# A change to a kernel

A Trainium2 kernel in Tile. Each change is traced through the code before it is run; then its result is given, and at the end why.

## The inputs

From the reference program:

~~~python
D_MODEL = 1024
BATCH = 1
SEQ = 256
DEPTH = 2
CHUNK = 64
SSD_HEAD_DIM = 64
SSD_WIDTH = D_MODEL // 2
SSD_HEADS = SSD_WIDTH // SSD_HEAD_DIM
SSD_GROUPS = 2
SSD_HPG = SSD_HEADS // SSD_GROUPS
SSD_STATE = 64
SSD_CONV = 4
SSD_XBC = SSD_WIDTH + 2 * SSD_GROUPS * SSD_STATE
RWKV_HEAD_DIM = 64
RWKV_WIDTH = D_MODEL // 4
RWKV_HEADS = RWKV_WIDTH // RWKV_HEAD_DIM
RWKV_DECAY_RANK = 32
RWKV_ICLR_RANK = 32
RWKV_GATE_RANK = 64
RWKV_SPLITS = [RWKV_WIDTH, RWKV_WIDTH, RWKV_WIDTH, RWKV_DECAY_RANK, RWKV_ICLR_RANK, RWKV_GATE_RANK]
RWKV_IN = sum(RWKV_SPLITS)
RWKV_GN_EPS = 64e-5
GLA_VALUE_DIM = 64
GLA_WIDTH = D_MODEL // 4
GLA_HEADS = GLA_WIDTH // GLA_VALUE_DIM
GLA_KEY_DIM = GLA_VALUE_DIM // 2
GLA_QK_WIDTH = GLA_HEADS * GLA_KEY_DIM
GLA_GATE_RANK = 16
GLA_GATE_TEMP = 16.0
MIX_WIDTH = SSD_WIDTH + RWKV_WIDTH + GLA_WIDTH
IN_SPLITS = [SSD_WIDTH, SSD_XBC, SSD_HEADS, RWKV_IN, GLA_QK_WIDTH, GLA_QK_WIDTH, GLA_WIDTH, GLA_WIDTH, GLA_GATE_RANK]
N_GROUPS = 4
~~~

The reference program's inputs, by name, type and shape:

~~~text
x: float32 [1, 256, 1024]
ln_in_g: float32 [1024]
ln_in_b: float32 [1024]
w_in: float32 [2, 1024, 2968]
ssd_conv_w: float32 [2, 4, 768]
ssd_conv_b: float32 [2, 768]
ssd_dt_bias: float32 [2, 8]
ssd_a_log: float32 [2, 8]
ssd_d: float32 [2, 8]
ssd_norm_g: float32 [2, 512]
rwkv_mu: float32 [2, 896]
rwkv_w0: float32 [2, 256]
rwkv_w2: float32 [2, 32, 256]
rwkv_a0: float32 [2, 256]
rwkv_a2: float32 [2, 32, 256]
rwkv_g2: float32 [2, 64, 256]
rwkv_k_k: float32 [2, 256]
rwkv_k_a: float32 [2, 256]
rwkv_r_k: float32 [2, 4, 64]
rwkv_ln_g: float32 [2, 256]
rwkv_ln_b: float32 [2, 256]
gla_w_a2: float32 [2, 16, 128]
gla_b_a: float32 [2, 128]
gla_norm_g: float32 [2, 256]
w_out: float32 [2, 1024, 1024]
ln1_g: float32 [2, 1024]
ln1_b: float32 [2, 1024]
moe_w_rg: float32 [2, 1024, 4]
moe_b_rg: float32 [2, 4]
moe_w_re: float32 [2, 1024, 32]
moe_b_re: float32 [2, 32]
moe_w_gate: float32 [2, 32, 1024, 512]
moe_w_up: float32 [2, 32, 1024, 512]
moe_w_down: float32 [2, 32, 512, 1024]
ln2_g: float32 [2, 1024]
ln2_b: float32 [2, 1024]
~~~

## The kernel

This version passes the check below. Parts that the changes do not touch are left out, as marked.

~~~python
import math
from contextlib import ExitStack, nullcontext
import concourse.bass as bass
import concourse.tile as tile
from concourse import mybir
from concourse.bass import ds
from concourse._compat import with_exitstack
F32 = mybir.dt.float32
F32R = mybir.dt.float32r
I32 = mybir.dt.int32
AF = mybir.ActivationFunctionType
OP = mybir.AluOpType
AX = mybir.AxisListType
L, T, D = 2, 256, 1024
N_IN = 2968
NE, FF = 32, 512
CAP = 32
QE = 4
NR = 5
NX = 3
NH = 10
PB = dict(r=3, d=3, s=2)
WB = dict(x=1, r=27, d=9, s=7, sh=4)
PRI = ("r", "side", "s", "g", "d")
LS = 2
GO = 0
CAP_R = 2.5
KW = 0.7
DL = 4
NA = 3
GR = 2
KINDS = ("R", "R", "X", "X", "R", "rrrr", "rrrr", "rrrr", "R", "rrrd", "H", "H", "R", "H", "H", "H", "ddds",
         "X", "rrrr", "rrrr", "rrrr")
ISSUE = 17
HH = 2
CN = 1
ZT = "r"
ZZ = "r"
COLS = dict(r=(1288, 256), v=(1800, 256), bc=(1024, 256), x0=(512, 256), x1=(768, 256), gg=(2696, 256), z0=(0, 256),
            z1=(256, 256), gk=(2312, 128), gv=(2440, 256))
ORDER = ("r", "v", "bc", "x0", "x1", "gk", "gv", "gg", "z0", "z1")
OUTS = (0, 1, 2, 3)
RS0 = 2
RES = 1
PR = 0
XG = (0, 1, 2)
LX = 1
WE = 1
SP = 2
FIRST = "lrq"
FT = "ddds"
FRONT = 1
SMB = 1
LNEXP = "natural_log_exp_and_others"
SUBV = 2
SV = 4
QO = (1, 0, 0, 1)
ALPHA = math.sqrt(2.0)
CDEC = math.exp(-0.5)
PP = {}
_o = 0
for _n, _c in [("cw", 24), ("cb", 6), ("sng", 4), ("mu", 7), ("w0", 2), ("a0", 2), ("kk", 2),
               ("ka", 2), ("rk", 2), ("lng", 2), ("lnb", 2), ("ba", 1), ("gng", 2), ("D", 4),
               ("g1", 8), ("b1", 8), ("gx", 8), ("bx", 8)]:
    PP[_n] = _o
    _o += _c
NPP = _o
CC = {}
_o = 0
for _n, _c in [("ident", 128), ("eps", 6), ("sel", 8), ("ones", 128), ("strict", 128), ("blk", 128),
               ("iota", 64), ("big", 72), ("sel16", 8)]:
    CC[_n] = _o
    _o += _c
NCC = _o
for _n, _c in [("m384", 384), ("neg", 128), ("lev", 192), ("half", 2), ("cen", 128), ("rmask", 128), ("pad", 62)]:
    CC[_n] = _o
    _o += _c
NCM = _o
NC0 = 142
@with_exitstack
def hybrid_trunk(ctx, tc, x, w_in, w_sm, pp, sw, rows, w_r, lnv, cst, w_out,
                 w_gate, w_up, w_down, out, dbg=None, stages=None):
    nc = tc.nc
    const = ctx.enter_context(tc.tile_pool(name="const", bufs=1))
    ring = ctx.enter_context(tc.tile_pool(name="ring", bufs=NR))
    hring = ctx.enter_context(tc.tile_pool(name="hring", bufs=NH))
    wk = ctx.enter_context(tc.tile_pool(name="wk", bufs=1))
    sm = ctx.enter_context(tc.tile_pool(name="sm", bufs=SMB))
    psp = ctx.enter_context(tc.tile_pool(name="psp", bufs=8, space=bass.MemoryType.PSUM))
    def shaped(t, shape):
        n = 1
        for s in shape:
            n *= s
        v = t[:, 0:n]
        if len(shape) == 2:
            v = v.rearrange("p (a b) -> p a b", a=shape[0])
        elif len(shape) == 3:
            v = v.rearrange("p (a b c) -> p a b c", a=shape[0], b=shape[1])
        elif len(shape) == 4:
            v = v.rearrange("p (a b c d) -> p a b c d", a=shape[0], b=shape[1], c=shape[2])
        return v
    cur = ["x"]
    def ps(*shape, tag=None):
        t = tag or cur[0]
        t = "r" if t == "x" else t
        return shaped(psp.tile([128, 512], F32, tag="ps_" + t, name="ps", bufs=PB[t]), shape)
    def w512(*shape, name="w", tag=None):
        t = tag or cur[0]
        return shaped(wk.tile([128, 512], F32, tag="w_" + t, name=name, bufs=WB[t]), shape)
    def w256(*shape, name="w", tag=None):
        t = (tag or cur[0]) + "h"
        return shaped(wk.tile([128, 264], F32, tag="w_" + t, name=name, bufs=WB[t]), shape)
    def wide(name):
        return ring.tile([128, 2048], F32, tag="xs", name=name, bufs=NX)
    def quarters_of(v):
        return [[v[:, (2 * t + n) * 512:(2 * t + n + 1) * 512] for n in range(2)] for t in range(2)]
    def quarters(name, tag=None):
        return [[w512(512, name=name, tag=tag) for n in range(2)] for t in range(2)]
    def small(n, name, bufs=None, dt=F32):
        return sm.tile([128, n], dt, tag=name, name=name, bufs=bufs)
# ... lines 121 to 123 left out
    def chain_t(i):
        if last_t[0] is not None:
            after(i, last_t[0])
        last_t[0] = i
    def act(out, in_, func, **kw):
        i = nc.scalar.activation(out, in_, func, **kw)
        if func in tabs:
            chain_t(i)
        return i
    def tables(name):
        chain_t(nc.scalar.preload_act_table_set(name))
    def after(a, b):
        tc.add_manual_dep(a.ins, b.ins.name, mybir.DependencyInfo(mybir.DependencyClass.NoSync,
                                                                  mybir.DependencyReason.DATA), reason="order")
    V = nc.vector
    G = nc.gpsimd
    class Line:
        def __init__(self, eng):
            self.eng, self.last = eng, None
        def __getattr__(self, name):
            def issue(*a, **k):
                return self.put(getattr(self.eng, name)(*a, **k))
            return issue
        def put(self, i):
            if self.last is not None:
                after(i, self.last)
            self.last = i
            return i
    Q = dict(P=Line(nc.tensor), A=Line(nc.scalar), V=Line(V), G=Line(G))
    flat = lambda a: a.rearrange("p a b -> p (a b)")
    def dump(name, ap):
        if dbg and name in dbg:
            nc.sync.dma_start(out=dbg[name], in_=ap)
    def dump_h(name, h):
        if dbg and name in dbg:
            for t in range(2):
                for n in range(2):
                    nc.sync.dma_start(out=dbg[name][:, t, n * 512:(n + 1) * 512], in_=h[t][n])
    xin = quarters_of(wide("h"))
    for t in range(2):
        for n in range(2):
            nc.sync.dma_start(out=xin[t][n], in_=x[0, t * 128:(t + 1) * 128, n * 512:(n + 1) * 512])
    C = const.tile([128, NCC], F32, name="C")
    P = const.tile([128, L, NPP], F32, name="P")
    ROWS = const.tile([128, L, 52], F32, name="ROWS")
# ... lines 169 to 190 left out
    def c(name, n=None, off=0):
        o = CC[name] + off
        return C[:, o:o + n]
# ... lines 194 to 198 left out
    HS = [slice(0, 64), slice(64, 128)]
    def p_(l, name, i=0, n=1):
        o = PP[name] + i
        return P[:, l, o:o + n]
    GB = const.tile([128, L, 2, 8], F32, name="GB")
    SEL = const.tile([64, 8], F32, name="SEL")
    IDR = const.tile([128, 128], F32, name="IDR")
    half, scaled, normed, powed = {}, [None], [None], [None]
    def stats(h, t, n):
        if t not in half:
            half[t] = small(2 * 6, "bst%d" % t).rearrange("p (c s) -> p c s", c=2), set()
        half[t][1].add(n)
        i = V.bn_stats(out=half[t][0][:, n, :], in_=h[t][n])
        if t and scaled[0] is not None:
            after(i, scaled[0])
    def norm_stats(h, t):
        for n in range(2):
            if t not in half or n not in half[t][1]:
                stats(h, t, n)
        stv = half.pop(t)[0]
        mv = small(2, "bmv%d" % t)
        rs = small(3, "brs%d" % t)
        V.bn_aggr(out=mv, in_=flat(stv))
        i = V.tensor_scalar(rs[:, 0:1], mv[:, 1:2], 1e-5, None, op0=OP.add)
        scaled[0] = i
        powed[0] = G.tensor_tensor(out=rs[:, 1:2], in0=rs[:, 0:1], in1=mhalf, op=OP.pow)
        return mv[:, 0:1], rs[:, 1:2], rs[:, 2:3]
    def normalize(h, dst, t, st=None):
        mean, rstd, nm = st or norm_stats(h, t)
        i = V.scalar_tensor_tensor(nm, mean, -1.0, rstd, op0=OP.mult, op1=OP.mult)
        normed[0] = V.tensor_scalar(dst[t][0], h[t][0], mean, rstd, op0=OP.subtract, op1=OP.mult)
        if st and t == 0:
            after(i, scaled[0])
            after(normed[0], scaled[0])
        act(dst[t][1], h[t][1], AF.Identity, scale=rstd, bias=nm)
    DP = const.tile([128, L, 41], F32, name="DP")
    def setup():
        G.tensor_copy(out=IDR.bitcast(F32R), in_=ident)
        for l in range(L):
            G.tensor_scalar(DP[:, l, 0:7], p_(l, "mu", 0, 7), -1.0, 1.0, op0=OP.mult, op1=OP.add)
            G.tensor_scalar(DP[:, l, 7:11], p_(l, "w0", 0, 4), 0.5, None, op0=OP.mult)
            G.tensor_scalar(DP[:, l, 11:13], p_(l, "ka", 0, 2), 0.5, None, op0=OP.mult)
            for o, n, k in ((15, "D", 4), (19, "sng", 4), (23, "gng", 2)):
                G.tensor_scalar(DP[:, l, o:o + k], p_(l, n, 0, k), 0.5, None, op0=OP.mult)
            G.tensor_scalar(DP[:, l, 25:41], p_(l, "g1", 0, 16), ALPHA, None, op0=OP.mult)
            G.tensor_scalar(DP[:, l, 13:15], p_(l, "ka", 0, 2), -0.5, 1.0, op0=OP.mult, op1=OP.add)
    last_x = [None, None]
    rows_gb = []
    def transposed(src, h, g, b, between):
        pt = [ps(2, 256, tag="rrrs"[kq]) for kq in range(4)]
        st = [norm_stats(src, t) for t in range(2)]
        for t in range(2):
            normalize(src, h, t, st[t])
            for k in range(8):
                nc.tensor.transpose(pt[k // 2][:, k % 2, t * 128:(t + 1) * 128],
                                    h[t][k // 4][:, (k % 4) * 128:(k % 4 + 1) * 128], ident)
        o = [w512(2, 256, name="xT", tag="r") for kq in range(4)]
        hi, lo = ([v[:, kq * 512:(kq + 1) * 512].rearrange("p (a b) -> p a b", a=2) for kq in range(4)]
                  for v in (wide("xh"), wide("xl")))
        def evac(kq):
            for a in range(2):
                k = kq * 2 + a
                if kq % 2:
                    V.tensor_scalar(o[kq][:, a], pt[kq][:, a], g[:, k:k + 1], b[:, k:k + 1], op0=OP.mult, op1=OP.add)
                else:
                    act(o[kq][:, a], pt[kq][:, a], AF.Identity, scale=g[:, k:k + 1], bias=b[:, k:k + 1])
        def parts(kq):
            if kq % 2:
                last_x[kq // 2] = act(hi[kq].bitcast(F32R), o[kq], AF.Copy)
            else:
                V.tensor_copy(out=hi[kq].bitcast(F32R), in_=o[kq])
            (G if kq in XG else V).tensor_tensor(out=lo[kq].bitcast(F32R), in0=o[kq], in1=hi[kq], op=OP.subtract)
        for kq in (0, 2):
            evac(kq)
            evac(kq + 1)
            parts(kq)
            parts(kq + 1)
        between()
        return [(hi[k // 2][:, k % 2].bitcast(F32R), lo[k // 2][:, k % 2].bitcast(F32R), o[k // 2][:, k % 2]) for k in range(8)]
    def affine(h, gi):
        for n in range(2):
            for i, op in ((0, OP.mult), (1, OP.add)):
                r = w512(512, name="lnv", tag="d")
                nc.scalar.dma_start(out=r, in_=bass.AP(tensor=lnv.tensor, offset=lnv.offset + (gi + i) * D + n * 512,
                                                       ap=[[0, 128], [1, 512]]))
                for t in range(2):
                    G.tensor_tensor(out=h[t][n], in0=h[t][n], in1=r, op=op)
                yield
    def bcast_rows():
        r, w = w512(512, name="lnr", tag="s"), wide("lnv")
        for n in range(2):
            for i in range(2):
                q = 32 * (2 * n + i)
                nc.gpsimd.dma_start(out=r[q:q + 1], in_=bass.AP(
                    tensor=lnv.tensor, offset=lnv.offset + (4 * L + i) * D + n * 512, ap=[[512, 1], [1, 512]]))
        for n in range(2):
            rows_gb.append([w[:, (2 * n + i) * 512:(2 * n + i + 1) * 512] for i in range(2)])
            for i in range(2):
                q = 32 * (2 * n + i)
                p = ps(512, tag="r")
                mm(p, lhsT=ones[q:q + 1], rhs=r[q:q + 1])
                act(rows_gb[n][i], p, AF.Copy)
    def finish(h, rows):
        st = [norm_stats(h, t) for t in range(2)]
        o = quarters_of(wide("h"))
        def scaled_(t, n):
            return V.scalar_tensor_tensor(o[t][n], h[t][n], st[t][0], rows[n][0], op0=OP.subtract, op1=OP.mult)
        def store(t, n):
            (nc.scalar if QO[2 * t + n] else nc.sync).dma_start(out=out[0, t * 128:(t + 1) * 128, n * 512:(n + 1) * 512], in_=o[t][n])
        def shifted(t, n, eng):
            i = eng.scalar_tensor_tensor(o[t][n], o[t][n], st[t][1], rows[n][1], op0=OP.mult, op1=OP.add)
            store(t, n)
            return i
        mean, rstd, nm = st[0]
        i = V.scalar_tensor_tensor(nm, mean, -1.0, rstd, op0=OP.mult, op1=OP.mult)
        j = scaled_(0, 0)
        after(j, i)
        after(j, scaled[0])
        act(o[0][1], h[0][1], AF.Identity, scale=rstd, bias=nm)
        after(G.tensor_tensor(out=o[0][1], in0=o[0][1], in1=rows[1][0], op=OP.mult), powed[0])
        i = shifted(0, 0, V)
        after(scaled_(1, 1), i)
        G.tensor_tensor(out=o[0][1], in0=o[0][1], in1=rows[1][1], op=OP.add)
        store(0, 1)
        scaled_(1, 0)
        shifted(1, 1, V)
        shifted(1, 0, V)
    def slot():
        return ring.tile([128, 2048], F32, tag="w", name="wslot")
    nsub = [0]
    last = [None]
    def split(w, eng=None):
        n = w.shape[1:]
        hi = shaped(hring.tile([128, 1024], F32, tag="wh", name="whi"), n)
        i = act(hi.bitcast(F32R), w, AF.Copy)
        if last[0] is not None:
            after(i, last[0])
        last[0] = i
        nsub[0] += 1
        if eng is None:
            eng = G if nsub[0] % SUBV == 0 and nsub[0] > SV else V
        lo = shaped(hring.tile([128, 1024], F32, tag="wh", name="wlo"), n)
        i = eng.tensor_tensor(out=lo.bitcast(F32R), in0=w, in1=hi, op=OP.subtract)
        if eng is V and normed[0] is not None:
            after(i, normed[0])
        return hi.bitcast(F32R), lo.bitcast(F32R)
    def mm3(out, lhs, rhs, start, stop):
        return (mm(out, lhsT=lhs[0], rhs=rhs[0], start=start, stop=False),
                mm(out, lhsT=lhs[0], rhs=rhs[1], start=False, stop=False),
                mm(out, lhsT=lhs[1], rhs=rhs[0], start=False, stop=stop))
    def load_in(l, c0, n):
        v = slot()[:, 0:8 * n]
        nc.sync.dma_start(out=v.rearrange("p (k c) -> p k c", k=8),
                          in_=w_in[l, :, c0:c0 + n].rearrange("(k p) c -> p k c", p=128))
        return v, n
    def blocks(l):
        r = []
        for q in range(NE // QE):
            es = range(QE * q, QE * q + QE)
            r += [w[l, e, i * 512:(i + 1) * 512, :] for w in (w_gate, w_up) for i in range(2) for e in es]
            r += [w_down[l, e, i * 256:(i + 1) * 256, :] for i in range(2) for e in es]
        return r
    order = [None]
    def fetch(out, in_):
        i = nc.sync.dma_start(out=out, in_=in_)
        if order[0]:
            if order[0] is not True:
                after(i, order[0])
            order[0] = i
    def load_rows(src, kind):
        k, n = src.shape[0] // 128, src.shape[1]
        src = src.rearrange("(p k) c -> p (k c)", p=128)
        if kind in "RX":
            v = slot() if kind == "R" else wide("wwide")
            fetch(v, src)
            return [v[:, j * 512:(j + 1) * 512] for j in range(4)]
        if kind == "H":
            r = []
            for i in range(2):
                v = hring.tile([128, 1024], F32, tag="wh", name="whalf")
                fetch(v, src[:, i * 1024:(i + 1) * 1024])
                r += [v[:, 0:512], v[:, 512:1024]]
            return r
        r = []
        for j in range(4):
            v = w512(512, name="wq", tag=kind[j])
            fetch(v, src[:, j * 512:(j + 1) * 512])
            r.append(v)
        return r
    class Weights:
        def __init__(self, l):
            self.w, self.wp, self.k = {}, {}, {}
            nsub[0] = 0
            for i, (n, o, k) in enumerate([("lrq", 2056, 256), ("k", 1544, 256)] + [(n, *COLS[n]) for n in ORDER]):
                v, k = load_in(l, o, k)
                self.w[n] = v.rearrange("p (k c) -> p k c", k=8)
                constants(l, i, self.k)
            for i in OUTS:
                v = slot().rearrange("p (k c) -> p k c", k=2)
                nc.sync.dma_start(out=v, in_=w_out[l, i * 256:(i + 1) * 256, :].rearrange("(k p) c -> p k c", p=128))
                self.w[i] = v
            self.order = [(n, m) for n in self.w for m in range(1 if n == "gk" else 2)]
        def ahead(self, n, eng=None):
            while self.order and len(self.wp) < n:
                n_, m = self.order.pop(0)
                w = self.w[n_]
                self.wp[n_, m] = split(w[:, m] if isinstance(n_, int) else w[:, m * 4:(m + 1) * 4] if n_ == "gv"
                                       else w[:, :, m * 128:(m + 1) * 128], eng)
        def parts(self, nm, m):
            while (nm, m) not in self.wp:
                self.ahead(len(self.wp) + 1)
            r = self.wp.pop((nm, m))
            self.ahead(NA)
            return r
    def mixer(l, h, xT, gi, W, WR):
        clock, blocked = [0.0], set()
        class Shared(dict):
            def __setitem__(self, k, v):
                dict.__setitem__(self, k, v)
                at[k] = clock[0] + DL
                blocked.clear()
        at = {}
        sh = Shared()
        SW = W.k["sw"]
        m384, tri, neg = W.k[0][:, 0:384], W.k[0][:, 0:128], W.k[0][:, 384:512]
        cen, rmask = W.k[1][:, 194:322], W.k[1][:, 322:450]
        QD = [w512(4, 4, 32, name="QD", tag="r") for b in range(2)]
        for b in range(2):
            G.memset(QD[b], 0.0)
        def proj(nm, nm_=2):
            p = ps(2, 256)
            for m in range(nm_):
                wp = W.parts(nm, m)
                if nm == FIRST and m == 0:
                    for j, (a, b) in enumerate(((0, 0), (1, 0), (0, 1))):
                        for k in range(8):
                            mm(p[:, m, :], lhsT=wp[a][:, k], rhs=xT[k][b], start=(j + k == 0), stop=(j + k == 9))
                    yield 2.6, 0, 1
                    continue
                for k in range(8):
                    mm3(p[:, m, :], [a[:, k] for a in wp], xT[k], k == 0, k == 7)
                    if k % GR == GR - 1:
                        yield 0.33 * GR, 0, 1
            return p
        mu = lambda i: p_(l, "mu", i)
        om = lambda i: DP[:, l, i:i + 1]
        def shift(dst, p, i):
            act(dst, p, AF.Copy, scale=om(i))
            V.scalar_tensor_tensor(dst[:, 1:256], p[:, 0:255], mu(i), dst[:, 1:256], op0=OP.mult, op1=OP.add)
        q2 = lambda a: a.rearrange("p (q c) t -> p q (c t)", q=2)
        def rwkv():
# ... lines 450 to 510 left out
            AR = [w512(2, 2, 2, 64, name="AR") for g in range(2)]
# ... lines 512 to 521 left out
            yield 0.9, 4.5
            lo, hi = ([slice(o, o + 32) for o in q] for q in ((0, 64), (32, 96)))
            TM, TA, XY = (w512(2, 8, 32, name=n) for n in ("TM", "TA", "XY"))
            Tm, TT, aT, aL = TM[:, 0], TM[:, 1], TA[:, 0], TA[:, 1]
            lev = lambda s: W.k[1][:, None, 32 * s:32 * s + 32].to_broadcast([128, 8, 32])
            cbs = [(c_, b) for c_ in range(4) for b in range(2)]
            blocks_ = [(q[a], w) for q in (lo, hi) for w in range(8) for a in range(2)]
            acopy = lambda out, in_: act(out, in_, AF.Copy)
            pb = ps(2, 8, 32)
            for q in range(2):
                for w, (c_, b) in enumerate(cbs):
                    for a, hs in enumerate(HS):
                        x, y = ar(hs, b, c_, 0)[:, 32 * q:32 * q + 32], bh[hs, 4 * b + c_]
                        if q == 0:
                            mm(pb[lo[a], 1, w], lhsT=x, rhs=y[:, 0:32])
                        else:
                            mm(pb[hi[a], :, w], lhsT=x, rhs=y.rearrange("p (e t) -> p e t", e=2))
            V.tensor_tensor(out=Tm, in0=pb[:, 1], in1=lev(0), op=OP.mult)
            V.tensor_tensor(out=Tm, in0=Tm, in1=lev(5), op=OP.add)
            V.transpose(out=aT, in_=pb[:, 1])
            V.transpose(out=TT, in_=Tm)
            for a in range(2):
                acopy(aL[hi[a]], pb[hi[a], 0])
            yield 1.3, 1
            rm0 = rmask[:, 0:64]
# ... lines 547 to 550 left out
            RB = [[w512(4, 2, 64, name="RB") for a in range(2)] for b in range(2)]
            BK = [w512(4, 2, 64, name="BK") for b in range(2)]
            PV = [w512(4, 2, 64, name="PV") for b in range(2)]
            KR = [w512(4, 64, name="KR") for a in range(2)]
            AZ = [w512(2, 2, 2, 64, name="AZ") for g in range(2)]
            rm1 = rmask[:, 64:128]
            bc4 = lambda v, hs: v[hs][:, None, :].to_broadcast([hs.stop - hs.start, 4, 64])
            ALL = slice(0, 128)
            def ends(x, pos):
                for b in range(2):
                    us = slice(4 * b, 4 * b + 4)
                    G.tensor_tensor(out=BK[b][:, :, (b + pos) % 2], in0=x[:, us],
                                    in1=ecw[:, us, 63:64].to_broadcast([128, 4, 64]), op=OP.mult)
# ... lines 564 to 630 left out
            for s in range(1, 5):
                X = XY[:, s % 2]
# ... lines 633 to 643 left out
            TF = w512(4, 2, 64, name="TF")
            TC = w512(4, 2, 64, name="TC")
# ... lines 646 to 648 left out
            Y = XY[:, 1]
            p = ps(8, 32)
            for w in range(8):
                for a in range(2):
                    mm(p[lo[a], w], lhsT=aL[hi[a], w], rhs=TT[hi[a], w])
            for a in range(2):
                (V.tensor_copy, acopy)[a](out=Y[lo[a]], in_=p[lo[a]])
            yield 0.7, 0.6
            p = ps(8, 32)
            for w in range(8):
                for a in range(2):
                    mm(p[hi[a], w], lhsT=Y[lo[a], w], rhs=Tm[lo[a], w])
            for a in range(2):
                (V.tensor_copy, acopy)[a](out=tf[hi[a], :, 0:32], in_=p[hi[a]])
            yield 0.7, 0.6
            p = ps(4, 2, 64)
# ... lines 665 to 670 left out
            PQ = w512(4, 2, 64, name="PQ")
# ... lines 672 to 682 left out
            GT = w512(8, 64, name="GT")
# ... lines 684 to 698 left out
            N = w512(8, 64, name="N")
            act(N, p, AF.Copy)
            yield 1.6, 1
            S = [None, N.rearrange("p (q c) t -> p q c t", q=2)[:, :, 0, :]]
# ... lines 703 to 736 left out
        def small_proj():
            pd = ps(256)
            for k in range(8):
                g = slice(32 * (k % 4), 32 * (k % 4) + 32)
                mm(pd[g], lhsT=W.k["wsm"][:, k], rhs=xT[k][2], start=(k < 4), stop=(k >= 4))
            dga = w256(256, name="dga", tag="s")
            V.tensor_copy(out=dga, in_=pd)
            sh["dga"] = dga
            yield 0.8, 0, 1
# ... lines 746 to 758 left out
        RT = []
# ... lines 760 to 793 left out
        def prep():
# ... lines 795 to 847 left out
            Q = w256(8, 32, name="Q")
# ... lines 849 to 858 left out
        def need(*keys):
            while any(k not in sh for k in keys):
                yield None
            yield 0, max(at[k] for k in keys) - clock[0]
        def ssd():
# ... lines 864 to 866 left out
            CB = []
# ... lines 868 to 933 left out
        def linear():
# ... lines 935 to 937 left out
            KB = []
            for bg in range(3):
                t = w512(4, 128, name="KB") if bg == 0 else w512(2, 256, name="KB")
                n, nb, b0 = (128, 4, 0) if bg == 0 else (256, 2, 2 + 2 * bg)
                for i in range(nb):
                    V.tensor_scalar(t[:, i], cum[:, 1:1 + n], rb[:, b0 + i:b0 + i + 1], -60.0, op0=OP.subtract, op1=OP.max)
                act(t, t, AF.Exp, scale=-1.0)
                V.tensor_tensor(out=t, in0=t, in1=kT[:, None, 0:n].to_broadcast([128, nb, n]), op=OP.mult)
                KB += [t[:, i] for i in range(nb)]
            vg = sh["vg"]
            yield 0, 4
# ... lines 949 to 985 left out
        F = []
        def out_proj(a, n0):
# ... lines 988 to 992 left out
            wp = [W.parts(n0, m) for m in range(2)]
            hi, lo = w512(2, 256, name="yh"), w512(2, 256, name="yl")
            act(hi.bitcast(F32R), a, AF.Copy)
            V.tensor_tensor(out=lo.bitcast(F32R), in0=a, in1=hi, op=OP.subtract)
            ap = [hi.bitcast(F32R), lo.bitcast(F32R)]
            for t in range(2):
                for n in range(2):
                    p = ps(512) if i < 2 else F[t][n]
                    for m in range(2):
                        j = mm3(p, [v[:, m, t * 128:(t + 1) * 128] for v in ap],
                                [v[:, n * 512:(n + 1) * 512] for v in wp[m]], m == 0 and i < 3,
                                i != 2 and m == 1)
                        if i == 3 and t == 1:
                            if n + m:
                                after(j[0], Q["P"].last)
                            Q["P"].last = j[2]
                    if i == 0:
                        V.scalar_tensor_tensor(h[t][n], h[t][n], ALPHA, p, op0=OP.mult, op1=OP.add)
                    elif i == 1 or i == 3 and t == 0:
                        V.tensor_tensor(out=h[t][n], in0=p, in1=h[t][n], op=OP.add)
                    if i == 3 and t == 1 and n == 0:
                        V.tensor_tensor(out=h[1][0], in0=p, in1=h[1][0], op=OP.add)
                        RT.append([turn(h[0], n_) for n_ in range(2)])
                yield 2.6, 0
        def projections():
            yield from dense()
            for n0 in OUTS:
                yield from need("o%d" % n0)
                yield from out_proj(sh["o%d" % n0], n0)
# ... lines 1022 to 1044 left out
        while streams:
            live = [q for q in streams if q[0] not in blocked]
            assert live, (sorted(blocked), list(sh), [(q[0], q[3]) for q in streams])
            ready = [q for q in live if q[3] <= clock[0]]
            if credit <= 0:
# ... lines 1050 to 1063 left out
            clock[0] += d[0]
            credit = credit - d[0] if q[1] == "r" and len(d) == 2 else min(CAP_R, credit + KW * d[0])
            q[3] = clock[0] + LS * d[1]
        cur[0] = "x"
# ... lines 1068 to 1081 left out
    def turn(v, n):
        p = ps(4, 128, tag="sr"[n])
        for k in range(4):
            Q["P"].transpose(p[:, k], v[n][:, k * 128:(k + 1) * 128], ident)
        a = w512(4, 128, name="zT", tag=ZT)
        Q["A"].activation(a, p, AF.Copy)
        return a
    def moe(l, src, part, early, WR, RT):
# ... lines 1090 to 1093 left out
        PE, A, DV, GP = Q["P"], Q["A"], Q["V"], Q["G"]
        h, h1 = src, src[1]
        zh, zl = quarters("z", ZZ), quarters("z", ZZ)
        lgG = small(8, "lgG").rearrange("p (t g) -> p t g", t=2)
# ... lines 1098 to 1104 left out
        def logits(t, n, a):
            for k in range(4):
                PE.matmul(pl[t], lhsT=a[:, k], rhs=WR[:, 4 * n + k, :], start=(n + k == 0), stop=(n * k == 3))
        def moments(t):
            DV.bn_aggr(out=mv[t], in_=flat(bst[t]))
            DV.tensor_scalar(rs[t][:, 0:1], mv[t][:, 1:2], 1e-5, None, op0=OP.add)
            GP.tensor_tensor(out=rs[t][:, 1:2], in0=rs[t][:, 0:1], in1=mhalf, op=OP.pow)
        def shift_(t):
            DV.scalar_tensor_tensor(rs[t][:, 2:3], mv[t][:, 0:1], -1.0, rs[t][:, 1:2], op0=OP.mult, op1=OP.mult)
        def offset(t):
            lu[t] = small(36, "lu%d" % t)
            DV.scalar_tensor_tensor(lu[t], su[:, 1], rs[t][:, 2:3], su[:, 0], op0=OP.mult, op1=OP.add)
        def scores(t):
            r = rs[t][:, 1:2]
            DV.scalar_tensor_tensor(lgG[:, t], pl[t][:, 0:4], r, lu[t][:, 0:4], op0=OP.mult, op1=OP.add)
            DV.scalar_tensor_tensor(lgE[:, 4 * t:4 * t + 4].rearrange("p u e -> p (u e)"), pl[t][:, 4:36], r,
                                    lu[t][:, 4:36], op0=OP.mult, op1=OP.add)
        by4 = lambda v: v.rearrange("p (m j) -> p j m", j=4)
        to4 = lambda v: v.rearrange("p (j m) -> p j m", j=4)
        def whole(t, n):
            A.activation(h[t][n], h[t][n], AF.Identity, scale=rs[t][:, 1:2], bias=rs[t][:, 2:3])
        def upper(t, n):
            A.activation(to4(zh[t][n]).bitcast(F32R), by4(h[t][n]), AF.Copy)
        def lower(t, n):
            return (V if t + n else DV).tensor_tensor(out=to4(zl[t][n]).bitcast(F32R), in0=by4(h[t][n]), in1=to4(zh[t][n]), op=OP.subtract)
# ... lines 1130 to 1158 left out
        def residual(t, n):
            p = ps(4, 128, tag="r" if t * 2 + n < RS0 else "s")
            for k in range(4):
                if 2 * t + n < RS0:
                    PE.transpose(p[:, k], h[t][n][:, k * 128:(k + 1) * 128], ident)
                    continue
                for a in range(2):
                    mm(p[:, k], lhsT=zp[a][t][n][:, k * 128:(k + 1) * 128], rhs=IDR.bitcast(F32R), start=(a == 0), stop=(a == 1))
            e = w512(4, 128, name="res", tag="s")
            for k in range(4):
                if 2 * t + n < RS0:
                    A.activation(e[:, k], p[:, k], AF.Identity, scale=DP[:, l, 25 + 4 * n + k:26 + 4 * n + k],
                                 bias=DP[:, l, 33 + 4 * n + k:34 + 4 * n + k])
                else:
                    act(e[:, k], p[:, k], AF.Identity, scale=gba[:, 4 * n + k:4 * n + k + 1], bias=gba[:, 8 + 4 * n + k:9 + 4 * n + k])
            yield
            for k in range(4):
                if 2 * t + n < RS0:
                    PE.matmul(acc[t][n][:, k * 128:(k + 1) * 128], lhsT=e[:, k], rhs=ident, start=(k == 0), stop=False)
                else:
                    mm(acc[t][n][:, k:512:4], lhsT=e[:, k], rhs=ident, start=False, stop=False)
# ... lines 1180 to 1184 left out
        def first_max(v, u, n, off, nm):
            run = small(u * n, nm + "r").rearrange("p (u n) -> p u n", u=u)
            V.tensor_tensor_scan(flat(run), c("big", u * n, off), flat(v), -3e38, op0=OP.min, op1=OP.max)
            yield
            top = tops[nm]
            V.tensor_tensor(out=top[:, :, 1:n + 1], in0=run, in1=run[:, :, n - 1:n].to_broadcast([128, u, n]), op=OP.is_equal)
            yield
            oh = small(u * n, nm + "o").rearrange("p (u n) -> p u n", u=u)
            V.tensor_tensor(out=oh, in0=top[:, :, 1:n + 1], in1=top[:, :, 0:n], op=OP.subtract)
            return run[:, :, n - 1], oh
# ... lines 1195 to 1201 left out
            V.tensor_reduce(out=gw, in_=ge, axis=AX.X, op=OP.add)
            yield
            V.reciprocal(out=gw, in_=gw)
            yield
            gww = small(8, "gww").rearrange("p (t n) -> p t n", t=2)
            V.tensor_tensor(out=gww, in0=og, in1=gw[:, :, None].to_broadcast([128, 2, 4]), op=OP.mult)
            return og, gww
        def experts():
            m1, o1 = yield from first_max(lgE, 8, 8, 0, "e")
            sel2 = small(64, "sel2").rearrange("p (u e) -> p u e", e=8)
            V.scalar_tensor_tensor(sel2, o1, -1e30, lgE, op0=OP.mult, op1=OP.add)
            yield
            m2, o2 = yield from first_max(sel2, 8, 8, 0, "f")
            return m1, o1, m2, o2
        runs, res = [group(), experts()], [None, None]
        while any(r is None for r in res):
            for i in range(2):
                if res[i] is None:
                    try:
                        next(runs[i])
                    except StopIteration as e:
                        res[i] = e.value
        (og, gww), (m1, o1, m2, o2) = res
        ou = og.rearrange("p t g -> p (t g)")[:, :, None].to_broadcast([128, 8, 8])
        SE = small(64, "SE").rearrange("p (u e) -> p u e", e=8)
        V.tensor_tensor(out=SE, in0=o1, in1=o2, op=OP.add)
        sel_ = V.tensor_tensor(out=SE, in0=SE, in1=ou, op=OP.mult)
        SE = SE.rearrange("p u e -> p (u e)")
        pr = ps(64)
        PE.matmul(pr[:, 0:32], lhsT=strict, rhs=SE[:, 0:32], start=True, stop=True)
        PE.matmul(pr[:, 32:64], lhsT=strict, rhs=SE[:, 32:64], start=True, stop=False)
        PE.matmul(pr[:, 32:64], lhsT=ones, rhs=SE[:, 0:32], start=False, stop=True)
        for t, n in ((0, 1), (1, 0)):
            after(lower(t, n), sel_)
        RM = small(64, "RM").rearrange("p (t n) -> p t n", t=2)
        ranks = V.scalar_tensor_tensor(RM.rearrange("p t n -> p (t n)"), pr, 1.0, SE, op0=OP.add, op1=OP.mult)
        after(lower(1, 1), ranks)
        def gates():
            q = small(8, "qv")
            V.tensor_tensor(out=q, in0=m2, in1=m1, op=OP.subtract)
            A.put(act(q, q, AF.Exp))
            w1 = small(8, "w1")
            V.tensor_scalar(w1, q, 1.0, None, op0=OP.add)
            V.reciprocal(out=w1, in_=w1)
            V.tensor_tensor(out=w1, in0=w1, in1=gww.rearrange("p t g -> p (t g)"), op=OP.mult)
            V.tensor_tensor(out=q, in0=w1, in1=q, op=OP.mult)
            i = V.tensor_tensor(out=o1, in0=o1, in1=w1[:, :, None].to_broadcast([128, 8, 8]), op=OP.mult)
            after(i, oh_)
            V.tensor_tensor(out=o2, in0=o2, in1=q[:, :, None].to_broadcast([128, 8, 8]), op=OP.mult)
            GA = small(64, "GA").rearrange("p (u e) -> p u e", e=8)
            V.tensor_tensor(out=GA, in0=o1, in1=o2, op=OP.add)
            return GA.rearrange("p (t g) e -> p t (g e)", t=2)
        def most():
            pn = ps(32)
            mm(pn, lhsT=ones, rhs=SE[:, 0:32], start=True, stop=False)
            mm(pn, lhsT=ones, rhs=SE[:, 32:64], start=False, stop=True)
            cnt = small(1, "cnt")
            V.tensor_reduce(out=cnt, in_=pn, axis=AX.X, op=OP.max)
            cnti = small(1, "cnti", dt=I32)
            V.tensor_copy(out=cnti, in_=cnt)
            return cnti
        iota = c("iota", CAP)[:, None, :].to_broadcast([128, 2 * QE, CAP])
        srcs = iter(blocks(l)[len(early):])
        nb = 6 * NE - len(early) - QE
        tail = ["H"] * (NH // 2) if l + 1 < L else []
        kinds = iter(((["R", "H"] * nb)[:nb - len(tail)]) + tail)
        for i in range(ISSUE, len(early)):
            early[i] = load_rows(*early[i])
        order[0] = None
        def take():
            return early.pop(0) if early else load_rows(next(srcs), next(kinds))
        def load(n):
            r = []
            for w in range(n):
                v = [take() for i in range(2 * QE)]
                r.append([[v[j], v[QE + j]] for j in range(QE)])
            return r
        def load_last():
            v = [take() for j in range(QE)]
            b = [next(srcs).rearrange("(p k) c -> p (k c)", p=128) for j in range(QE)]
            t = [[None] * 4 for j in range(QE)]
            for q in (0, 2, 1, 3):
                for j in range(QE):
                    t[j][q] = w512(512, name="wq", tag="r")
                    nc.sync.dma_start(out=t[j][q], in_=b[j][:, q * 512:(q + 1) * 512])
            return [[v[j], t[j]] for j in range(QE)]
        xg, ohf, GA, cnti, oh_ = [], None, None, None, None
        ES = [slice(j * CAP, (j + 1) * CAP) for j in range(QE)]
        def gather(q):
            nonlocal xg, ohf, oh_
            ohf = w512(2, 2 * QE, CAP, name="oh", tag="d")
            oh = ohf.bitcast(F32R)
            for t in range(2):
                oh_ = V.tensor_tensor(out=oh[:, t], in0=iota,
                                in1=RM[:, t, QE * q:QE * q + 2 * QE, None].to_broadcast([128, 2 * QE, CAP]), op=OP.is_equal)
            xg = []
            for kq in range(4):
                p = ps(2, 256, tag="rs"[kq % 2])
                for i in range(2):
                    k = kq * 2 + i
                    for a in range(2):
                        for t in range(2):
                            mm(p[:, i, :], lhsT=zp[a][t][k // 4][:, k % 4 * 128:k % 4 * 128 + 128],
                               rhs=oh[:, t].rearrange("p a b -> p (a b)"), start=(t + a == 0), stop=(t + a == 2))
                a = w512(2, 256, name="xg", tag="d")
                for i in range(2):
                    k = kq * 2 + i
                    g, b = GB[:, l, 0, k:k + 1], GB[:, l, 1, k:k + 1]
                    if kq % 2:
                        act(a[:, i], p[:, i], AF.Identity, scale=g, bias=b)
                    else:
                        V.tensor_scalar(a[:, i], p[:, i], g, b, op0=OP.mult, op1=OP.add)
                xg.append(a)
            if q == 0:
                for v in rr:
                    next(v, None)
        def up(q, Wg, Wu):
            o = q % 2 * 128
            ohp = [ohf[:, t].rearrange("p a b -> p (a b)")[:, o:o + 128] for t in range(2)]
            pg, pu = ps(512), ps(512)
            for pp_, Wx in ((pg, Wg), (pu, Wu)):
                for k in range(8):
                    for j, es in enumerate(ES):
                        mm(pp_[es], lhsT=xg[k // 2][:, k % 2, o + es.start:o + es.stop],
                           rhs=Wx[j][k // 4][k % 4], start=(k == 0), stop=(k == 7))
            hh = w512(512, name="hh", tag="s")
            act(hh, pg, AF.Silu)
            for i in range(HH):
                w = slice(512 // HH * i, 512 // HH * (i + 1))
                V.tensor_tensor(out=hh[:, w], in0=pu[:, w], in1=hh[:, w], op=OP.mult)
            pgt = ps(256 + QE, tag="s")
            for t in range(2):
                nc.tensor.transpose(pgt[:, t * 128:(t + 1) * 128], ohp[t], ident)
            for t in range(2):
                mm(pgt[:, 256:256 + QE], lhsT=ohp[t], rhs=GA[:, t, QE * q:QE * q + QE], start=(t == 0), stop=(t == 1))
            gT = w256(256, name="gT", tag="s")
            V.tensor_copy(out=gT.bitcast(F32R), in_=pgt[:, 0:256])
            gs = small(1, "gs", bufs=2)
            for j, es in enumerate(ES):
                V.tensor_copy(out=gs[es], in_=pgt[es, 256 + j:257 + j])
            pt = ps(4, 128)
            hT = w512(4, 128, name="hT", tag="s")
            for i in range(HH):
                w = slice(4 // HH * i, 4 // HH * (i + 1))
                for j in range(w.start, w.stop):
                    nc.tensor.transpose(pt[:, j, :], hh[:, j // 2 * 256 + j % 2:j // 2 * 256 + 256:2], ident)
                act(hT[:, w], pt[:, w], AF.Copy)
            return hT, gT.bitcast(F32R), gs
        def down(q, Wd, hT, gT, gs):
            last = q == NE // QE - 1
            py = [None, None]
            for i in range(2 if last else 1):
                for n in range(2):
                    if i == 0:
                        py[n] = ps(512)
                    for k in (2 * i, 2 * i + 1) if last else range(4):
                        for j, es in enumerate(ES):
                            mm(py[n][es], lhsT=hT[:, k, es],
                               rhs=Wd[j][k // 2][k % 2 * 2 + n], start=(k == 0), stop=(k == 3))
                    if last:
                        continue
                    weigh(q, n, py[n], gT, gs)
            if last:
                for n in range(2):
                    weigh(q, n, py[n], gT, gs)
        def weigh(q, n, py, gT, gs):
            last = q == NE // QE - 1
            yh, yl = w512(512, name="yy", tag="s"), w512(512, name="yy", tag="s")
            act(yh.bitcast(F32R), py, AF.Copy, scale=gs)
            V.scalar_tensor_tensor(yl.bitcast(F32R), py, gs, yh, op0=OP.mult, op1=OP.subtract)
            for t in range(2):
                for k, v in enumerate((yh, yl)):
                    mm(acc[t][n], lhsT=gT[:, t * 128:(t + 1) * 128], rhs=v.bitcast(F32R),
                       start=(q + k == 0 and 2 * t + n >= RS0), stop=(q + k == NE // QE))
                if last and n == 0:
                    stats(acc, t, n)
        for q in range(NE // QE):
            last = q == NE // QE - 1
            W3 = load(2) + ([load_last()] if last else load(1))
            if q % 2 == 0:
                gather(q)
            if l == L - 1 and last:
                bcast_rows()
            if q == 0:
                GA = gates()
            r = residual(*divmod(q - RES + RS0, 2)) if 0 <= q - RES < 4 - RS0 else iter(())
            next(r, None)
            u = up(q, *W3[:2])
            next(r, None)
            if q == CN:
                cnti = most()
            down(q, W3[2], *u)
        return acc, zp, RM, GA, cnti
    def overflow(l, zp, hs, RM, GA, cnti):
        v = nc.values_load(cnti[0:1, 0:1], min_val=0, max_val=T)
        with tc.If(v > CAP):
            ro = small(64, "ovr", bufs=1)
            go = small(64, "ovg", bufs=1)
            V.tensor_copy(out=ro, in_=RM.rearrange("p t n -> p (t n)"))
            V.tensor_copy(out=go, in_=GA.rearrange("p t n -> p (t n)"))
            rov = ro.rearrange("p (t n) -> p t n", t=2)
            gov = go.rearrange("p (t n) -> p t n", t=2)
            with tc.For_i(0, NE, 1) as e:
                for base in range(CAP, T, 64):
                    nb = 64
                    oh = w512(2, nb, name="soh", tag="d")
                    gh = w512(2, nb, name="sgh", tag="d")
                    rs_ = small(2, "srs")
                    V.tensor_scalar(rs_, rov[:, :, 0], float(-base), None, op0=OP.add)
                    for t in range(2):
                        V.tensor_scalar(oh[:, t], c("iota", 64), rs_[:, t:t + 1], None, op0=OP.is_equal)
                        V.tensor_scalar(gh[:, t], oh[:, t], gov[:, t, 0:1], None, op0=OP.mult)
                    pgt = ps(256)
                    for t in range(2):
                        nc.tensor.transpose(pgt[0:nb, t * 128:(t + 1) * 128], gh[:, t], ident)
                    gT = w512(256, name="sgT", tag="d")
                    V.tensor_copy(out=gT[0:nb], in_=pgt[0:nb])
                    p = ps(8, nb)
                    for k in range(8):
                        for t in range(2):
                            for a in range(2):
                                mm(p[:, k, :], lhsT=zp[a][t][k // 4][:, (k % 4) * 128:(k % 4 + 1) * 128].bitcast(F32),
                                   rhs=oh[:, t], start=(t + a == 0), stop=(t + a == 2))
                    xg = w512(8, nb, name="sxg", tag="d")
                    for k in range(8):
                        V.tensor_scalar(xg[:, k], p[:, k], GB[:, l, 0, k:k + 1], GB[:, l, 1, k:k + 1], op0=OP.mult, op1=OP.add)
                    res = []
                    for w in (w_gate, w_up):
                        p = ps(512)
                        for k in range(8):
                            wt = w512(512, name="swt", tag="r")
                            nc.sync.dma_start(out=wt, in_=w[l, ds(e, 1), k // 4 * 512:k // 4 * 512 + 512, :].rearrange(
                                "o (p j) f -> j p (o f)", j=4)[k % 4])
                            mm(p[0:nb], lhsT=xg[:, k, :], rhs=wt, start=(k == 0), stop=(k == 7))
                        res.append(p)
                    hh = w512(512, name="shh", tag="s")
                    act(hh[0:nb], res[0][0:nb], AF.Silu)
                    V.tensor_tensor(out=hh[0:nb], in0=res[1][0:nb], in1=hh[0:nb], op=OP.mult)
                    pt = ps(4, nb)
                    for j in range(4):
                        nc.tensor.transpose(pt[:, j, :], hh[0:nb, j * 128:(j + 1) * 128], ident[0:nb, 0:nb])
                    hT = w512(4, nb, name="shT", tag="s")
                    V.tensor_copy(out=hT, in_=pt)
                    for n in range(2):
                        py = ps(512)
                        for k in range(4):
                            wt = w512(512, name="swt", tag="r")
                            nc.sync.dma_start(out=wt, in_=w_down[l, ds(e, 1), k * 128:(k + 1) * 128, n * 512:(n + 1) * 512].rearrange("o p f -> p (o f)"))
                            mm(py[0:nb], lhsT=hT[:, k, :], rhs=wt, start=(k == 0), stop=(k == 3))
                        yy = w512(512, name="syy", tag="s")
                        V.tensor_copy(out=yy[0:nb], in_=py[0:nb])
                        for t in range(2):
                            po = ps(512)
                            mm(po, lhsT=gT[0:nb, t * 128:(t + 1) * 128], rhs=yy[0:nb])
                            ya = w512(512, name="sya", tag="s")
                            V.tensor_copy(out=ya, in_=po)
                            V.tensor_tensor(out=hs[t][n], in0=ya, in1=hs[t][n], op=OP.add)
# ... lines 1459 to 1462 left out
            for t in range(2):
                stats(hs, t, 0)
    src, h, gi, W = xin, xin, 0, Weights(0)
    def between():
        if l > 0:
            W.ahead(WE, V)
    for l in range(L):
        xT = transposed(src, h, p_(l, "gx", 0, 8), p_(l, "bx", 0, 8), between)
        if l == 0:
            setup()
        last[0] = last_x[LX]
        WR = w512(8, 36, name="WR", tag="x")
        nc.sync.dma_start(out=WR, in_=w_r[l].rearrange("(k p) c -> p k c", p=128))
        F, part, RT = mixer(l, h, xT, gi, W, WR)
        if stages == "mixer":
            break
        early, order[0] = list(zip(blocks(l), KINDS)), True
        for i in range(ISSUE):
            early[i] = load_rows(*early[i])
        acc, zp, RM, GA, cnti = moe(l, F, part, early, WR, RT)
        overflow(l, zp, acc, RM, GA, cnti)
        if l + 1 < L:
            W = Weights(l + 1)
            src, h, gi = acc, quarters_of(wide("h")), 4 + 4 * l
    if stages is None:
        finish(acc, rows_gb)
# ... lines 1489 to 1520 left out
    def put(n, v):
        cst[:, CC[n]:CC[n] + v.shape[1]] = v
# ... lines 1523 to 1544 left out
_ORDER = ["x", "w_in", "w_sm", "pp", "sw", "rows", "w_r", "lnv", "cst", "w_out", "w_gate", "w_up", "w_down"]
def kernel(**inputs):
    import concourse.bacc as _bacc
    import concourse.tile as _tile
    from concourse import mybir as _mybir
    from concourse.bass_utils import run_bass_kernel_spmd as _run
    arrays = _layout(inputs)
    nc = _bacc.Bacc("TRN2", target_bir_lowering=False, num_devices=1)
    args = [nc.dram_tensor(f"in_{n}_dram", arrays[n].shape, _mybir.dt.from_np(arrays[n].dtype),
                           kind="ExternalInput").ap() for n in _ORDER]
    out = nc.dram_tensor("out_0_dram", (1, T, D), F32, kind="ExternalOutput").ap()
    with _tile.TileContext(nc) as tc:
# ... lines 1557 to 1560 left out
~~~

## The check

Each version is built for the chip and then run in the instruction-level simulator with its race detector on. The run must end, and the outputs must be finite and agree with the reference within bounds. A version can fail by a data race, a semaphore race, a deadlock, NaN or inf, wrong values, a read of memory that it has not written, or a refusal by the build. The simulator fills memory that was never written with NaN and refuses most reads of bytes that still belong to an earlier tile. Tile gives a tile its slot at its first write; tiles of one tag take their slots in the order in which the code first writes them, while other ready work may be reordered; a deadlock over slots is found when the kernel is built.

## Change 1, to the kernel above

~~~diff
--- before.py
+++ after.py
@@ -18,7 +18,7 @@
 QE = 4
 NR = 5
 NX = 3
-NH = 10
+NH = 5
 PB = dict(r=3, d=3, s=2)
 WB = dict(x=1, r=27, d=9, s=7, sh=4)
 PRI = ("r", "side", "s", "g", "d")
@@ -329,7 +329,8 @@
     last = [None]
     def split(w, eng=None):
         n = w.shape[1:]
-        hi = shaped(hring.tile([128, 1024], F32, tag="wh", name="whi"), n)
+        v = hring.tile([128, 2048], F32, tag="wh", name="wparts")
+        hi, lo = shaped(v, n), shaped(v[:, 1024:2048], n)
         i = act(hi.bitcast(F32R), w, AF.Copy)
         if last[0] is not None:
             after(i, last[0])
@@ -337,7 +338,6 @@
         nsub[0] += 1
         if eng is None:
             eng = G if nsub[0] % SUBV == 0 and nsub[0] > SV else V
-        lo = shaped(hring.tile([128, 1024], F32, tag="wh", name="wlo"), n)
         i = eng.tensor_tensor(out=lo.bitcast(F32R), in0=w, in1=hi, op=OP.subtract)
         if eng is V and normed[0] is not None:
             after(i, normed[0])
@@ -368,17 +368,10 @@
     def load_rows(src, kind):
         k, n = src.shape[0] // 128, src.shape[1]
         src = src.rearrange("(p k) c -> p (k c)", p=128)
-        if kind in "RX":
-            v = slot() if kind == "R" else wide("wwide")
+        if kind in "RXH":
+            v = slot() if kind == "R" else wide("wwide") if kind == "X" else hring.tile([128, 2048], F32, tag="wh", name="wring")
             fetch(v, src)
             return [v[:, j * 512:(j + 1) * 512] for j in range(4)]
-        if kind == "H":
-            r = []
-            for i in range(2):
-                v = hring.tile([128, 1024], F32, tag="wh", name="whalf")
-                fetch(v, src[:, i * 1024:(i + 1) * 1024])
-                r += [v[:, 0:512], v[:, 512:1024]]
-            return r
         r = []
         for j in range(4):
             v = w512(512, name="wq", tag=kind[j])
@@ -1263,8 +1256,8 @@
         iota = c("iota", CAP)[:, None, :].to_broadcast([128, 2 * QE, CAP])
         srcs = iter(blocks(l)[len(early):])
         nb = 6 * NE - len(early) - QE
-        tail = ["H"] * (NH // 2) if l + 1 < L else []
-        kinds = iter(((["R", "H"] * nb)[:nb - len(tail)]) + tail)
+        tail = ["X"] * NX + ["H"] * NH if l + 1 < L else ["R", "H"] * 5
+        kinds = iter((list("RHRHXRHRHXRHX" * nb)[:nb - len(tail)]) + tail)
         for i in range(ISSUE, len(early)):
             early[i] = load_rows(*early[i])
         order[0] = None
@@ -1380,8 +1373,6 @@
             W3 = load(2) + ([load_last()] if last else load(1))
             if q % 2 == 0:
                 gather(q)
-            if l == L - 1 and last:
-                bcast_rows()
             if q == 0:
                 GA = gates()
             r = residual(*divmod(q - RES + RS0, 2)) if 0 <= q - RES < 4 - RS0 else iter(())
@@ -1391,6 +1382,8 @@
             if q == CN:
                 cnti = most()
             down(q, W3[2], *u)
+            if l == L - 1 and q == NE // QE - 2:
+                bcast_rows()
         return acc, zp, RM, GA, cnti
     def overflow(l, zp, hs, RM, GA, cnti):
         v = nc.values_load(cnti[0:1, 0:1], min_val=0, max_val=T)
~~~

### Trace

1. Hunks in order.
- `NH` 10 → 5: bufs of `hring` (tag "wh").
- `split`: one [128, 2048] "wh" tile; `hi` is columns 0:n, `lo` starts at column 1024.
- `split`: the separate `lo` tile is removed.
- `load_rows`: kind "H" becomes one [128, 2048] "wh" tile and one DMA.
- `moe`: new `tail` and kind pattern, which bring "X" (tag "xs", `NX` = 3 slots) into the expert stream.
- `bcast_rows()` is removed from the top of q = 7.
- `bcast_rows()` is added after `down` of q = 6 in the last layer; it touches `wide("lnv")` (tag "xs"), "w_s" and "ps_r".

2. Space. "wh" held 10 × 4096 B and now holds 5 × 8192 B, 40960 B per partition both times.

3. `split` operands. The largest n is 1024 elements ([8,128], [4,256], [1024]), so `hi` fits 0:1024 and `lo` fits 1024:2048 at byte offset 4096. `act` writes `hi` and the subtract writes `lo` before any matmul reads them. A pair took two of ten slots and now takes one of five. The slot is released after the readers of both halves, and `mm3` reads both. The "gk" split (m = 0) is [8,128] as well. Capacity in pairs is unchanged.

4. Early "H" blocks. `KINDS` has 21 entries, with H at 10, 11, 13, 14, 15: five tiles in five slots. X at 2, 3, 17 and R at 0, 1, 4, 8, 12 are unchanged. An H block is now released whole, after all its readers in `up` or `down` of its own q. The returned views equal the old four 512-column pieces.

5. Counting the stream. `blocks(l)` has 8 × 24 = 192 entries. If `len(early)` is still 21 here (lines 1090 to 1093 and 1130 to 1158 are left out), nb = 192 − 21 − 4 = 167, and stream index s is block 21 + s. Within a q, positions 0-7 are gate, 8-15 up, 16-23 down. The pattern "RHRHXRHRHXRHX" has 5 R, 5 H and 3 X per 13, equal to the slot counts, with X at offsets 4, 9, 12.

6. Do the gate/up loads starve? The loop is `for k in range(8): for j, es in enumerate(ES)` with `Wx[j][k // 4]`, so only four consecutive blocks must be resident together: k 0-3 uses the first four, k 4-7 the next four. Each R or H tile waits for a tile five uses back in its tag, about 13 blocks earlier, whose readers come earlier on TensorE. No cycle arises in R or H.

7. Do the down loads starve? For q < 7, `down` runs n = 0 over k 0-3, then n = 1, and both use `Wd[j][0]` and `Wd[j][1]`. All eight down blocks are therefore live together. Any eight consecutive pattern entries, wrap included, hold at most 2 X: the offsets run 4, 9, 12, 17, 22, 25, and three X span at least nine entries. They hold at most 4 R or 4 H. Two free "xs" slots suffice for the cyclic part.

8. Who else holds "xs" during `moe`? The candidates are the layer's `h` (`xin = quarters_of(wide("h"))` in layer 0, a new `wide("h")` in layer 1), `xh` and `xl`, and in the last layer `lnv` (step 12). The early X blocks 2, 3 and 17 need slots. Blocks 2 and 3 are live together with k 0-3 of the first gate pass, so at least two slots come free. `xh` and `xl` die with the projections. Whether the layer's `h` tile outlives the start of `moe` depends on what `mixer` returns as `F` and on `acc`, and those lines (988 to 992 in out_proj, 1068 to 1081, 1090 to 1093, 1130 to 1158) are left out. `zp` comes from "w_r" quarters, and `acc` is a matmul target, so it is PSUM. The last printed reads of `h` are `upper`, `lower` and the first two `residual` calls, all before the expert loop or in q = 0. The printed lines show all three slots free after q = 0.

9. Tail for l = 0. The tail is 3 X + 5 H, 8 entries, at s 159-166, blocks 180-187. q = 7 starts at block 168, so positions 12-14 are X, 15-19 are H, and 20-23 come from `load_last` on "w_r".
- The cyclic part ends at s = 158 (158 mod 13 = 2). The last X are s = 147, 152, 155, which are blocks 168, 173, 176, positions 0, 5, 8.
- Tail X at position 12 waits for position 0, 13 waits for 5, and 14 waits for 8. Position 8 is read in `pu` k 0-3, before k 4-7 needs position 14. That closes.
- H tiles before the tail are s = 149, 151, 154, 157 (positions 2, 4, 7, 10) and s = 146 (q = 6, position 23). Position 15 waits for q = 6's down, and 16-19 wait for positions 2, 4, 7, 10, all read in `up`. That closes too.

10. Next layer. `wide("h")`, `xh` and `xl` follow three X tiles that are freed in `up` of q = 7. `split` tiles follow H tiles freed in the last `down`. `overflow` takes no "xs" or "wh" tile in its printed lines.

11. Tail for l = 1. `["R", "H"] * 5` covers s 157-166, blocks 178-187, positions 10-19, with five of each tag. Each waits for an earlier position of its tag. R at 10, 12, 14, 16, 18 follows R at s = 148, 150, 153, 156 (positions 1, 3, 6, 9) and s = 145 (q = 6). So 10 waits on q = 6, 12 on 1, 14 on 3, 16 on 6 and 18 on 9. Every releasing read precedes the dependent matmul. H behaves likewise.

12. `bcast_rows` after q = 6. The `lnv` tile is first written by `act(rows_gb[n][i], p, AF.Copy)` and is held until `finish`. In code order the "xs" writes are q = 6's X tiles, then `lnv`, then q = 7's X at positions 0, 5, 8, then `o` in `finish`.
- q = 6 covers s 123-146, with its last X at s = 134, 139, 142 (positions 11, 16, 19).
- `lnv` takes the slot of position 11.
- q = 7 position 0 takes the slot of position 16, and position 5 that of position 19. Both are freed by q = 6's `down`.
- Position 8 finds one slot held by `lnv`. Does it wait for `lnv`, whose release needs `finish`? Tile allocates from a free pool of the tag, so it takes the slot of position 0 after `pg` k 0-3. `o` then takes position 5's slot. The cycle does not form.

13. Queue order around step 12. q = 7's first X load on the sync queue must follow the first write of `lnv` on ScalarE. That write needs an "xs" slot (step 12), a GpSimd DMA, a "w_s" slot, a "ps_r" bank and the first of the four matmuls placed after `down` of q = 6, none of which needs a q = 7 load. The matmuls read `r[q:q + 1]`, exactly the rows the DMAs write. Each `p` is its own PSUM tile, but "ps_r" has three slots, so of the row tiles 0, 32, 64, 96 at least one writes a bank that an earlier `p` held, and only after the `act` that reads that `p`. At this point `hT`, `hh`, `yh` and `yl` have finished, so "w_s" has room.

14. Values. The blocks reach `take()` in the same order with the same layout `(p k) c -> p (k c)`, and only their buffers differ. `rows_gb` is filled before `finish` reads it.

15. Weighing. No wrong read, illegal operand or space growth appears. The riskiest new access is the X load at position 8 of q = 7 in the last layer, made while `lnv` pins one "xs" slot. It is closed by the `for k in range(8)` order in `up`, which frees position 0 after k = 3, and by the tail `["R", "H"] * 5`, which asks for no further X. A slot deadlock remains possible only through the left-out lifetime of `h`. The forecast is a pass.

Verdict before the run: it passes the check (chance of passing: 77 in 100).

### Result

The version passed the check. It also gave the right result on a Trainium2 chip.

## Why change 1 passed

A near version deadlocked:

~~~text
DeadlockException: Deadlock detected!
Tile ps_8634 (needed by I-8635, InstMatmult from kernel.py::299) is waiting for a slot of tag 'ps_r' of pool 'psp' (bufs=3); all of that tag's slots are held by ps_8625, ps_8628, ps_8631.
Tile lnv_8620 (needed by I-8627, InstActivation from kernel.py::129) is waiting for a slot of tag 'xs' of pool 'ring' (bufs=3); all of that tag's slots are held by wwide_8547, wwide_8557, wwide_8563.
Tile wslot_8571 (needed by I-8572, InstDMACopy from kernel.py::363) is waiting for a slot of tag 'w' of pool 'ring' (bufs=5); all of that tag's slots are held by wslot_8549, wslot_8553, wslot_8559, wslot_8565, wslot_8567.
[cut]
~~~

From that version to this one:

~~~diff
--- before.py
+++ after.py
@@ -1374,6 +1374,4 @@
             if q % 2 == 0:
                 gather(q)
-            if l == L - 1 and last:
-                bcast_rows()
             if q == 0:
                 GA = gates()
@@ -1385,4 +1383,6 @@
                 cnti = most()
             down(q, W3[2], *u)
+            if l == L - 1 and q == NE // QE - 2:
+                bcast_rows()
         return acc, zp, RM, GA, cnti
     def overflow(l, zp, hs, RM, GA, cnti):
~~~

The tightest place is tag "xs". It has `NX = 3` slots, and the new kind pattern and `bcast_rows`'s `wide("lnv")` now share them.

The near version called `bcast_rows()` at the top of q = 7, after `W3 = load(2) + ...` had already written that trip's three "X" tiles (positions 0, 5, 8). The message shows `lnv_8620` waiting for "xs", held by `wwide_8547`, `wwide_8557` and `wwide_8563`, which are those three: the tile numbers step by two per block from `wwide_8547`, and the `wslot` tiles in the message fall at positions 1, 3, 6, 9, 10 and 12, where the pattern and the tail put "R". Their readers are in `up` of the same q.

The `act(rows_gb[n][i], p, AF.Copy)` that writes `lnv` could not run, so three of the `ps(512, tag="r")` tiles stayed held (`ps_8625`, `ps_8628`, `ps_8631`). `ps_8634` waited for `ps_r` (bufs=3), and the later `pg` of `up` could get no slot behind it. The stated rule applies: tiles of one tag are first written in code order.

`if l == L - 1 and q == NE // QE - 2: bcast_rows()`, placed after `down`, puts `lnv` ahead of q = 7's "X" tiles, behind tiles that q = 6 frees. Two slots then carry positions 0, 5 and 8, because `for k in range(8)` frees position 0 after k = 3.

The original kernel had the same call at the top of q = 7. It was safe there because its stream used only `["R", "H"]`.

The trace in hindsight. The forecast was right. Steps 12 and 13 decided it: `lnv` is written before q = 7's "X" loads and needs nothing from them, and position 8 reuses position 0's slot. Step 10 is wrong in one detail: of the five tail H tiles, position 15 is an up block and is freed in `up` of q = 7; only positions 16-19 are freed in the last `down`. This does not affect the result. Step 5 assumed `len(early)` is 21, and step 8 rested on left-out lines for the lifetime of `h`. The pass settles that doubt: no "xs" deadlock arises from it. The trace never tested the removed call position against the new pattern, which is where the near version deadlocked.

To carry over. When a change routes streamed loads into a tag with few slots, list every other tile of that tag in code order. Check that its first write does not follow tiles filling all slots whose readers need a PSUM slot held by that write's input.
